# A change to a kernel

A Trainium2 kernel in raw Bass. Each change is traced through the code before it is run; then its result is given, and at the end why.

## The inputs

From the reference program:

~~~python
D_MODEL = 1024
BATCH = 1
SEQ = 512
DEPTH = 1
DEC_BATCH = 8
DEC_SEQ = 8
PAST_LEN = 2048
PAGE_SIZE = 128
A_GROUPS = ((128, 1), (512, 4), (2048, 16))
A_N_GROUPS = 3
A_HEADS = 8
A_HEAD_DIM = 64
A_WIDTH = A_HEADS * A_HEAD_DIM
A_STEPS = 128
A_BLOCK = 128
B_CHUNK = 128
B_GROUPS = 8
B_WIDTH = D_MODEL
B_GROUP_DIM = B_WIDTH // B_GROUPS
MOE_GROUPS = 4
MOE_EXPERTS_PER_GROUP = 4
MOE_EXPERTS = MOE_GROUPS * MOE_EXPERTS_PER_GROUP
MOE_TOP_K = 2
MOE_HIDDEN = 512
EPS = 1e-6
IN_COLS = 3 * A_N_GROUPS * A_WIDTH + 2 * B_WIDTH + 2 * D_MODEL
kernel_name = 'hybrid_dilated_attn_sgu_hmoe_step'
_drawn_inputs = setup_inputs
def setup_inputs(seed: int = 0) -> dict:
    key = jax.random.key(seed)
    ks = iter(jax.random.split(key, 40))
    def nrm(shape, scale):
        return jax.random.normal(next(ks), shape, jnp.float32) * scale
    L, D = DEPTH, D_MODEL
    x_prompt = nrm((BATCH, SEQ, D), 1.0)
    x_sample = nrm((DEC_BATCH, DEC_SEQ, D), 1.0)
    cache_kv_w128 = nrm((L, DEC_BATCH, min(A_GROUPS[0][0], PAST_LEN), 2, A_HEADS, A_HEAD_DIM), 1.0)
    cache_kv_w512 = nrm((L, DEC_BATCH, min(A_GROUPS[1][0], PAST_LEN), 2, A_HEADS, A_HEAD_DIM), 1.0)
    cache_kv_w2048 = nrm((L, DEC_BATCH, min(A_GROUPS[2][0], PAST_LEN), 2, A_HEADS, A_HEAD_DIM), 1.0)
    c_prompt = nrm((BATCH, D), 1.0)
    c_sample = nrm((DEC_BATCH, D), 1.0)
    return {
        'x_prompt': x_prompt,
        'x_sample': x_sample,
        'cache_kv_w128': cache_kv_w128,
        'cache_kv_w512': cache_kv_w512,
        'cache_kv_w2048': cache_kv_w2048,
        'c_prompt': c_prompt,
        'c_sample': c_sample,
        'w_ada': nrm((L, D, 6 * D), 0.5 * D ** -0.5),
        'b_ada': nrm((L, 6 * D), 0.02),
        'norm1_g': 1.0 + nrm((L, D), 0.05),
        'norm2_g': 1.0 + nrm((L, D), 0.05),
        'w_in': nrm((L, D, IN_COLS), D ** -0.5),
        'sgu_ln_g': 1.0 + nrm((L, B_WIDTH), 0.05),
        'sgu_ln_b': nrm((L, B_WIDTH), 0.02),
        'sgu_w': jnp.tril(nrm((L, B_GROUPS, B_CHUNK, B_CHUNK), B_CHUNK ** -0.5)),
        'sgu_b': 1.0 + nrm((L, B_GROUPS, B_CHUNK), 0.1),
        'w_pa': nrm((L, A_WIDTH, D), A_WIDTH ** -0.5),
        'w_pb': nrm((L, B_WIDTH, D), B_WIDTH ** -0.5),
        'w_o': nrm((L, D, D), D ** -0.5),
        'w_route_group': nrm((L, D, MOE_GROUPS), D ** -0.5),
        'b_route_group': nrm((L, MOE_GROUPS), 0.01),
        'w_route_expert': nrm((L, MOE_GROUPS, D, MOE_EXPERTS_PER_GROUP), D ** -0.5),
        'b_route_expert': nrm((L, MOE_GROUPS, MOE_EXPERTS_PER_GROUP), 0.01),
        'w_gate': nrm((L, MOE_EXPERTS, D, MOE_HIDDEN), D ** -0.5),
        'w_up': nrm((L, MOE_EXPERTS, D, MOE_HIDDEN), D ** -0.5),
        'w_down': nrm((L, MOE_EXPERTS, MOE_HIDDEN, D), MOE_HIDDEN ** -0.5),
        'normf_g': 1.0 + nrm((D,), 0.05),
        'w_ada_final': nrm((D, 2 * D), 0.5 * D ** -0.5),
        'b_ada_final': nrm((2 * D,), 0.02),
    }
def setup_inputs(seed=0):
    import zlib
    import numpy as np
    out = dict(_drawn_inputs(seed))
    spreads = {}
    factors = {'cache_kv_w128': 5.943,
     'cache_kv_w512': 2.905,
     'norm2_g': 3.394,
     'sgu_ln_b': 2.753,
     'sgu_b': 4.274,
     'b_route_group': 8.0,
     'b_route_expert': 8.0,
     'cache_kv_w2048': 4.329}
    for name, (base, spread) in spreads.items():
        noise = np.random.default_rng([zlib.crc32(name.encode()), seed]).standard_normal(out[name].shape)
        drawn = base * np.exp(spread * noise) if base else spread * noise
        out[name] = __import__('jax').numpy.asarray(drawn.astype(out[name].dtype))
    for name, factor in factors.items():
        out[name] = (out[name] * factor).astype(out[name].dtype)
    return out
~~~

## The kernel

This version passes the check below. Parts that the changes do not touch are left out, as marked.

~~~python
from contextlib import ExitStack
import numpy as np
import concourse.bass as bass
from concourse import mybir
F32 = mybir.dt.float32
F32R = mybir.dt.float32r
U32 = mybir.dt.uint32
ALU = mybir.AluOpType
ACT = mybir.ActivationFunctionType
AX = mybir.AxisListType
P = 128
D = 1024
KD = D // P
SEQ, NB, NT = 512, 8, 8
NS = NB * NT
TILES = 5
ROWS = [P] * 4 + [NS]
TOK = SEQ + NS
H, DH = 8, 64
AW = H * DH
# ... lines 21 to 23 left out
CH = 512
E_ALL, FF = 16, 512
# ... lines 26 to 29 left out
SLOTS = 4
SLOT = 4096
# ... lines 32 to 35 left out
KEYS = STEPS + NT
KT_SLOTS = 10
QUADS = ((0, 1), (1, 5), (5, 9), (9, 13))
WORK = 14936
OW = AW + 16
# ... lines 41 to 44 left out
    at = 0
# ... lines 46 to 57 left out
    def put(name, rows, a):
        c[:rows, CST[name][0]:CST[name][1]] = a
# ... lines 60 to 115 left out
def copy_keys(tp, KT, kTs, wait_keys_read):
    def copy(eng, unit, b, x):
        u, n = tp.first[f"kt{b}x{x}"], XT * b + x
        dst = KT[:, n % KT_SLOTS, :, :]
# ... lines 120 to 127 left out
        src = tp.bank(u).rearrange("p (k n) -> p k n", k=4)
# ... lines 129 to 133 left out
class Ring:
# ... lines 135 to 137 left out
        self.users, self.first = [], {}
        self.turn, self.at, self.before = list(range(len(banks))), [], []
    def stage(self, name, uses, user):
        self.first[name] = len(self.users)
        self.users += [user] * uses
        for _ in range(uses):
            b = self.turn.pop(0)
            self.turn.append(b)
            earlier = [m for m, used in enumerate(self.at) if used == b]
            self.before.append(earlier[-1] if earlier else None)
            self.at.append(b)
    def rotate(self, turn):
        self.turn = list(turn)
    def bank(self, m):
        return self.banks[self.at[m]]
    def wait_empty(self, pe, m):
        if self.before[m] is not None:
            self.wait_emptied(pe, self.before[m])
    def wait_emptied(self, eng, m):
        user = self.users[m]
        eng.wait_ge(self.emptied[user], self.users[:m + 1].count(user))
    def wait_filled(self, eng, m):
        eng.wait_ge(self.filled, m + 1)
    def done(self, m):
        return self.emptied[self.users[m]]
def build(nc, t, out):
    ctx = ExitStack()
    with ctx:
# ... lines 166 to 171 left out
        MIX0 = HT0 + 2 * KD * TOK
        WK0 = MIX0 + TILES * D
        KEPT0 = WK0 + WORK
        STAT0 = KEPT0 + 768 * 2 + 1536 + 2304
        base = -(-nc.sbuf_base // 32) * 32
        arena = ctx.enter_context(nc.sbuf_tensor("arena", [P, STAT0 + 672], F32))
        cst = ctx.enter_context(nc.sbuf_tensor("cst", [P, CONST_W], F32))
        kept, stat = arena[:, KEPT0:STAT0], arena[:, STAT0:STAT0 + 672]
        psum = ctx.enter_context(nc.psum_tensor("psum", [P, 8, CH], F32))
# ... lines 181 to 191 left out
        def at(start, *shape):
            return shaped(arena[:, start:start + int(np.prod(shape))], shape)
        laid = {}
        def part(start, *shape):
            n = int(np.prod(shape))
            if (start, n) not in laid:
                laid[start, n] = nc.alloc_sbuf_tensor_at(f"part_{start}_{n}", [P, n], F32R, offset=base + 4 * start)
            return shaped(laid[start, n][:, :], shape)
        def parts(start, lo_start, *shape):
            return part(start, *shape), part(lo_start, *shape)
        def slot(n):
            return at((n % SLOTS) * SLOT, SLOT)
        def half_slot(n):
            first = (n % SLOTS) * SLOT
            return at(first, 4, CH), *parts(first + HALF, first, 4, CH)
        hT, hT_lo = parts(HT0, HT0 + KD * TOK, KD, TOK)
        h4_raw = at(HT0, KD, TOK)[:, :, SEQ:TOK]
        h4, h4_lo = parts(KEPT0, KEPT0 + KD * NS, KD, NS)
        mix = at(MIX0, TILES, D)
        mixc = at(MIX0, KD, SEQ)
# ... lines 212 to 218 stand in the diff
        h_raw = shaped(nc.alloc_sbuf_tensor_at("h_raw", [P, KD * TOK], F32, offset=base + 4 * (HT0 + KD * TOK))[:, :], (KD, TOK))
        lng, lnb = at(WK0 + 5120, D), at(WK0 + 6144, D)
        x0 = at(WK0 + 7168, TILES, D)
        obT, obT_lo = parts(WK0, KEPT0, KD, TOK)
        ob4_raw = at(WK0, KD, TOK)[:, :, SEQ:TOK]
# ... lines 224 to 241 left out
        KT = at(MIX0, KT_SLOTS, 4, KEYS)
        om = at(MIX0 + 5440, AW)
        pT01, pT2, pTn = at(MIX0 + 5952, 2, P), at(MIX0 + 6208, 2, P), at(MIX0 + 6464, P)
        ssc = at(MIX0 + 6592, 2, 3, KEYS)
        sbias = at(MIX0 + 7408, 3, KEYS)
# ... lines 247 to 263 stand in the diff
        lgT, fold = kept[:, 1416:1416 + TILES * P], kept[:, 2568:2588]
        hot = [kept[:, a:a + TILES * P].rearrange("p (i n) -> p i n", i=TILES) for a in (0, 3072, 1200)]
        slot_hot = stat[:, 592:595].bitcast(U32)
        ssa, ssb, vara = stat[:, 176:181], stat[:, 181:186], stat[:, 186:191]
        brt = stat[:, 312:332]
# ... lines 269 to 290 left out
        earlier, nth = rt(780, TILES + 1, 16), rt(880, TILES, 16)
# ... lines 292 to 294 left out
        TAIL0 = MOE_SLOTS * SLOT
        xg = at(TAIL0, 2, D)
        yb = at(TAIL0 + 2 * D, 2, D)
        acT, acT_lo = parts(TAIL0 + 4 * D, TAIL0 + 4 * D + CH, 4, P)
# ... lines 299 to 311 stand in the diff
        bns = stat[:, 176:236].rearrange("p (i n) -> p i n", i=TILES)
        mv = stat[:, 240:250].rearrange("p (i n) -> p i n", i=TILES)
        nmin = stat[:, 176:208].rearrange("p (i h) -> p i h", i=4)
# ... lines 315 to 317 left out
        slot_in = [sem(f"slot_in{i}") for i in range(SLOTS)]
        mm_filled, mm_act, mm_dve = sem("mm_filled"), sem("mm_act"), sem("mm_dve")
        tp_filled, tp_act, tp_dve = sem("tp_filled"), sem("tp_act"), sem("tp_dve")
# ... lines 321 to 370 left out
        mm = Ring([psum[:, b, :] for b in range(5)], mm_filled, mm_act, mm_dve)
        ada_bank = psum[:, 5, :]
        tp = Ring([psum[:, b, :] for b in (6, 7, 5)], tp_filled, tp_act, tp_dve)
# ... lines 374 to 404 left out
        for b in range(NB + 2):
# ... lines 406 to 411 left out
            if b >= 2:
                tp.stage(f"ot{b - 2}", 1, "act")
            if b == NB:
                mm.stage("ga0", TILES, "act")
                tp.stage(f"pt{b - 1}", 1, "dve")
# ... lines 417 to 423 stand in the diff
        THIRD_LAST = max(m for m, used in enumerate(tp.at) if used == 2)
        tp.stage("shift", 3, "dve")
        tp.stage("mix", 2, "dve")
        mm.stage("wo", 2 * TILES, "dve")
        Z_ORDER = [z for i in range(TILES + 2) for z in ([(i, 0)] if i < TILES else []) + ([(i - 2, 1)] if i >= 2 else [])]
        tp.stage("z", 2 * TILES, "act")
        mm.stage("lgT", TILES - 1, "act")
# ... lines 431 to 441 left out
        w_in, w_ada, w_adaf = t["w_in"][0], t["w_ada"][0], t["w_ada_final"]
        ADA_COLS = 4 * CH
        ada = [(w_ada, t["b_ada"][0], G) for G in range(3)] + [(w_adaf, t["b_ada_final"], 0)]
        QKV = 3 * 3 * AW
        stream, S0 = [], {}
        slot_last = []
        split = []
        def put(name, last, *srcs):
            S0.setdefault(name, []).extend(range(len(stream), len(stream) + len(srcs)))
            stream.extend(srcs)
            slot_last.extend(last)
            split.extend([False] * len(srcs))
        def put_chunks(name, last, w, js, between=None):
            for j, pair_ in zip(js, last):
                for m, h in zip(pair_, halves(w, j)):
                    put(name, [m], h)
                    split[-1] = True
                if between is not None:
                    put_ada(between, 2, 2)
        def paired(name, j):
            return name != "wo" and (name, j) not in (("v", 0), ("gb", 0))
        def columns_first(name):
            return name[0] == "q" or name in ("gb", "pb", "ga0", "ga1")
# ... lines 465 to 470 stand in the diff
        def quarters(m):
            return [(mm.bank(m)[64 * q:64 * q + NS, 256 * q:256 * q + 256], slice(256 * q, 256 * q + 256)) for q in range(2)]
        ada_at = [[] for _ in ada]
        def put_ada(G, count, together=1):
            w, _, col = ada[G]
# ... lines 476 to 496 left out
        for b in range(NB + 1):
            if b < NB:
                kv_slots(b, 0, [("kt", tp.first[f"kt{b}x{x - 1}"]) for x in (CLS0[2], XT)])
            if b == NB:
                put_chunks("ga0", projected("ga0"), w_in, [QKV // CH + 4])
# ... lines 502 to 508 stand in the diff
        for n, src in enumerate(stream):
            totals[n % SLOTS] += 16 * (len(src) if isinstance(src, list) else 1)
# ... lines 511 to 517 stand in the diff
            if g == 0:
                return ap[:, i * P:(i + 1) * P]
            return ap[:, i:SEQ:4]
# ... lines 521 to 523 left out
        def rounds_of(eng):
            tp.wait_emptied(eng, tp.first["pos"])
            return eng.value_load(rounds_u[0:1, 0:1], min_val=1, max_val=EROWS // CAP)
        def prime(eng, count, *sems):
            for s in sems:
                eng.sem_inc(s, count)
        block = ctx.enter_context(nc.Block())
        def wait_slot_read(eng, n):
            last = slot_last[n]
            if isinstance(last, tuple):
                eng.wait_ge(ada_read if last[0] == "ada" else tp_filled, last[1] + 1)
            else:
                eng.wait_ge(mm_filled, last + 1)
        def wait_samples_read(eng, n):
            if n in lead_of:
                name, j, half = lead_of[n]
                if half == 0:
# ... lines 541 to 546 stand in the diff
            if quad == 3:
                eng.wait_ge(mm_filled, mm.first[f"ss{b}"] + 1)
            else:
                eng.wait_ge(kt_read, 3 * b + quad + 1)
        def store_rows(eng, G):
            eng.wait_ge(ada_out, G + 1)
            for j in range(4):
                r, at_ = 4 * (G - 1) + j, 32 * j
                cols = slice((r % 6) * CH, (r % 6 + 1) * CH)
                eng.dma_start(modp[r // 6:r // 6 + 1, cols], row_a[at_:at_ + 1, :]).then_inc(row_out, 16)
                eng.dma_start(mods[r // 6].rearrange("(b t) n -> b t n", t=NT)[:, :, cols],
                              row_a[at_ + 1:at_ + 9, :].unsqueeze(1).to_broadcast([NB, NT, CH])).then_inc(row_out, 16)
        def load_modulation(eng, norm):
            eng.wait_ge(row_out, 32 * (8, 12)[norm])
            for v, which in enumerate((2, 0, 1)):
                cols = slice(v * D, (v + 1) * D)
                eng.dma_start(mod[:, which, 0, :], modp[norm:norm + 1, cols].partition_broadcast(P)).then_inc(mod_in[norm], 16)
                eng.dma_start(mod[0:NS, which, 1, :], mods[norm, :, cols]).then_inc(mod_in[norm], 16)
        @block.sync
        def _(sp):
            sp.dma_start(x0[:, 0:4, :], t["x_prompt"][0].rearrange("(i p) d -> p i d", p=P)).then_inc(x_in, 16)
            sp.dma_start(x0[0:NS, 4, :], t["x_sample"].rearrange("b t d -> (b t) d")).then_inc(x_in, 16)
            for n, src in enumerate(stream):
                if n >= SLOTS:
                    wait_slot_read(sp, n - SLOTS)
                if split[n]:
                    sp.dma_start(half_slot(n)[0], src).then_inc(slot_in[n % SLOTS], 16)
                else:
                    for part_, a in src if isinstance(src, list) else [(slice(0, src.shape[1]), src)]:
                        dst = slot(n).rearrange("p (k n) -> p k n", n=a.shape[-1])[:, part_, :]
                        sp.dma_start(dst, a).then_inc(slot_in[n % SLOTS], 16)
# ... lines 578 to 580 left out
            def load(w, e, at_, h):
                src = w[bass.ds(e, 1)] if at_ < 4 else w[bass.ds(e, 1), :, h * CH:(h + 1) * CH]
                src = src.rearrange("a (k p) n -> p (a k) n", p=P)
# ... lines 584 to 590 stand in the diff
            for h in range(2):
                load(t["w_down"][0], 0, 4, h)
            sp.wait_ge(mm_filled, mm.first["lgT"] + TILES - 1)
# ... lines 594 to 617 left out
            for i in range(TILES):
                sp.wait_ge(y_done, i + 1)
                dst = out["y_prompt"][i * P:(i + 1) * P, :] if i < 4 else out["y_sample"]
# ... lines 621 to 623 left out
        def _(pool):
# ... lines 625 to 628 left out
            def load_biases(dst, G, signal):
                _, b, col = ada[G]
# ... lines 631 to 672 left out
            for g in range(3):
# ... lines 674 to 695 left out
                for i in range(4):
                    if g == 2 and i == 3:
                        pool.wait_ge(mm_filled, mm.first["s23"] + 2)
# ... lines 699 to 704 left out
            for g in range(3):
                pool.dma_start(oin[:, :, g * OW:(g + 1) * OW], oscr[g].rearrange("(i p) n -> p i n", p=P)).then_inc(oin_in, 16)
            pool.memset(Qm[:, 2048:4112], 0.0).then_inc(q_zero, 1)
            for b in range(NB):
                if b >= 2:
                    pool.wait_ge(mm_filled, mm.first[f"so{b - 2}"] + 1)
# ... lines 711 to 713 left out
            pool.wait_ge(mm_filled, mm.first[f"ss{NB - 1}"] + 1)
# ... lines 715 to 721 left out
            pool.dma_start(brt[:, 0:4], t["b_route_group"].partition_broadcast(P)).then_inc(rt_in, 16)
            pool.dma_start(brt[:, 4:20], t["b_route_expert"].rearrange("a g e -> a (g e)").partition_broadcast(P)).then_inc(rt_in, 16)
            pool.wait_ge(row_out, 32 * 8)
            pool.dma_start(shift9[0:1, :], modp[0:1, D:2 * D]).then_inc(shift_in, 16)
            pool.dma_start(shift9[1:9, :], mods[0].rearrange("(b t) n -> b t n", t=NT)[:, 0, D:2 * D]).then_inc(shift_in, 16)
            tp.wait_filled(pool, tp.first[f"ot{NB - 1}"])
            pool.dma_start(mixc, mixd).then_inc(mix_back, 16)
            pool.dma_start(mix[0:NS, 4, :], mixd4).then_inc(mix_back, 16)
            load_modulation(pool, 0)
            mm.wait_emptied(pool, mm.first["pa"] + 9)
            pool.dma_start(x1[:, 0:4, :], t["x_prompt"][0].rearrange("(i p) d -> p i d", p=P)).then_inc(x1_in, 16)
            pool.dma_start(x1[0:NS, 4, :], t["x_sample"].rearrange("b t d -> (b t) d")).then_inc(x1_in, 16)
            for i in range(TILES):
                pool.wait_ge(h2_done, i + 1)
                pool.dma_start(h2d[i * P:i * P + ROWS[i], :], hrow[0:ROWS[i], i, :]).then_inc(h2_out, 16)
            pool.wait_ge(gain_used, 1)
            pool.dma_start(gain, t["normf_g"].rearrange("(a n) -> a n", a=1).partition_broadcast(P)).then_inc(gain_in, 16)
            pool.wait_ge(h2_out, 16 * TILES)
            for e in range(3):
# ... lines 741 to 743 left out
                pool.indirect_dma_start(xg[:, e % 2, :], None, h2d, bass.IndirectOffsetOnAxis(
                    ap=slot_hot[:, e:e + 1], axis=0), bounds_check=TOK - 1, oob_is_err=False).then_inc(xg_in[e % 2], 16)
# ... lines 746 to 751 left out
            for par in range(2):
                pool.dma_start(yd[2 * TOK + par:2 * TOK + par + 1, :], h2d[par:par + 1, :]).then_inc(y_out[par], 16)
            pool.wait_ge(tok_out, 16 * 2 * TILES)
            pool.wait_ge(y_zeroed, 16 * (2 * TOK // P))
# ... lines 756 to 758 left out
            def fetch(pair_, par, turned, loads):
                row = ((pair_ % PAIRS) * 2 + par) * EROWS + (pair_ // PAIRS) * CAP
                pool.wait_ge(x_filled, turned)
# ... lines 762 to 797 left out
        def _(pe):
            used = [0]
            def slot_wait(n):
                pe.wait_ge(slot_in[n % SLOTS], slot_total[n])
# ... lines 802 to 808 left out
            def half_wait(n):
                pe.wait_ge(lo_done, halves_to[n])
            last_product = [None]
            def three_passes(out_, hi, lo, w_hi, w_lo, start, stop):
                nc.tensor.matmul(out_, hi, w_hi, start=start, stop=False)
                nc.tensor.matmul(out_, hi, w_lo, start=False, stop=False)
                last_product[0] = nc.tensor.matmul(out_, lo, w_hi, start=False, stop=stop)
            def tally(signal):
                last_product[0].then_inc(signal, 1)
# ... lines 818 to 827 left out
            def project(name, lhs, j, g=0, ahead=(None, None), at_=(1, 1), between=None):
                for half in range(2):
                    tiles = range(4) if paired(name, j) else range(TILES)
                    for i in tiles:
                        if i == at_[half] and ahead[half] is not None:
                            samples_product(*ahead[half], 1 - half)
                        half_product(name, lhs, j, g, half, i)
                        if between is not None:
                            between(half, i)
# ... lines 837 to 1044 left out
            def quad_scores(b, quad):
                m = mm.first[f"ss{b}"]
                x0_, x1_ = QUADS[quad]
                g, first, last = (0, 1, 2, 2)[quad], quad < 3, quad != 2
                cols = slice(g * KEYS, (g + 1) * KEYS)
# ... lines 1050 to 1073 left out
            def attend(b):
# ... lines 1075 to 1092 left out
                ins.then_inc(mm_filled, 1)
# ... lines 1094 to 1102 left out
            for b in range(NB + 2):
# ... lines 1104 to 1115 left out
                if b == NB:
                    for half in range(2):
                        samples_product("ga1", 0, h4_raw, half)
                if 2 <= b <= 5:
# ... lines 1120 to 1129 stand in the diff
                if c == 1:
                    u = tp.first["shift"] + 1
                    pe.wait_ge(rt_in, 16 * 7)
                    tp.wait_emptied(pe, u - 1)
                    tp.wait_empty(pe, u)
                    for k in range(KD):
# ... lines 1136 to 1153 stand in the diff
            nc.tensor.matmul(tp.bank(u)[:, 0:20], c_("selmod", 9)[:, 0:P], shift_lg9, start=True, stop=True)
            nc.tensor.matmul(tp.bank(u)[0:NS, 20:40], c_("selmod", 9)[:, P:P + NS], shift_lg9, start=True, stop=True
                             ).then_inc(tp_filled, 1)
            for i in range(TILES):
# ... lines 1158 to 1164 stand in the diff
                if i == 4:
                    tp.wait_emptied(pe, tp.first["mix"] + 1)
                half_product("wo", None, 0, 0, 0, i)
# ... lines 1168 to 1174 left out
            def routed(i):
                n, bank = ROWS[i], ada_bank
                tp.wait_emptied(pe, tp.first["z"] + Z_ORDER.index((i, 1)))
# ... lines 1178 to 1187 left out
                ins.then_inc(mm_filled if i else lgT_filled, 1)
# ... lines 1189 to 1225 left out
            nc.tensor.matmul(tp.bank(m)[:, 0:80], c_("before"), mask.rearrange("p i e -> p (i e)"), start=True, stop=False)
# ... lines 1227 to 1299 left out
            last = rounds * E_ALL
# ... lines 1301 to 1304 left out
            for i in range(TILES):
# ... lines 1306 to 1311 left out
                for c in range(2):
                    u, cols = psum[0:n, LAST_BANKS[i][c], :], slice(c * CH, (c + 1) * CH)
# ... lines 1314 to 1319 left out
        def _(act):
            steps = [0]
            def own(ins):
                steps[0] += 1
                ins.then_inc(act_step, 1)
                act.wait_ge(act_step, steps[0])
            def empty_samples(m, dst, func, scale=1.0):
                mm.wait_filled(act, m)
                for src, cols in quarters(m):
                    ins = nc.scalar.activation(dst[:, cols], src, func, scale=scale)
                ins.then_inc(mm.done(m), 1)
            def empty(ring, m, dst, n, func, scale=1.0, cols=CH, src=None):
                ring.wait_filled(act, m)
                nc.scalar.activation(dst, ring.bank(m)[0:n, 0:cols] if src is None else src, func,
                                     scale=scale).then_inc(ring.done(m), 1)
            parted = [0]
            def split_to(last):
                for n in range(parted[0], min(last + 1, N_SLOTS)):
                    if split[n]:
                        raw, hi, _ = half_slot(n)
                        act.wait_ge(slot_in[n % SLOTS], slot_total[n])
                        nc.scalar.activation(hi, raw, ACT.Copy).then_inc(hi_done, 1)
                    parted[0] = n + 1
            def turn_hi(first, u, n, dst):
                tp.wait_filled(act, first + u)
                nc.scalar.activation(dst, tp.bank(first + u)[:, 0:4 * n].rearrange("p (k n) -> p k n", k=4),
                                     ACT.Copy).then_inc(turned_hi, 1)
            def turn_in(first, u, n, dst):
                m = first + u
                empty(tp, m, dst, P, ACT.Copy, src=tp.bank(m)[:, 0:4 * n].rearrange("p (k n) -> p k n", k=4))
# ... lines 1350 to 1369 left out
            for k in range(KD):
                x = h_raw[:, k, 0:SEQ]
                own(nc.scalar.activation(x, x, ACT.Identity, scale=modT[:, 1, k, 0:1], bias=modT[:, 0, k, 0:1]))
                nc.scalar.activation(hT[:, k, 0:SEQ], x, ACT.Copy).then_inc(h_hi, 1)
# ... lines 1374 to 1376 left out
                    split_to(S0["v"][1])
            split_to(S0["v"][3])
            def empty_tiles(name, j, dst, func, cols, scale=1.0, turned=None):
# ... lines 1380 to 1386 stand in the diff
                        empty(mm, bank_of(name, j, i), dst[0:n, i, cols], n, func, scale)
            for j in range(2):
                split_to(S0["v"][3] + 2 * j)
                empty_tiles("v", j, mix, ACT.Gelu_apprx_tanh, slice(j * CH, (j + 1) * CH))
# ... lines 1391 to 1407 left out
            def copy_q(g):
                empty_samples(bank_of(f"q{g}", 0, 4), qn4[0:NS, :], ACT.Copy, scale=DH ** -0.5)
                for i in range(4):
# ... lines 1411 to 1413 left out
                    dst, src = qT[:, i, :], mm.bank(m)
                    if g:
                        dst, src = dst.rearrange("p (r n) -> p n r", r=4), src.rearrange("p (n r) -> p n r", r=4)
# ... lines 1417 to 1425 left out
            def turned(g, i, keys):
# ... lines 1427 to 1431 left out
            for g in range(3):
# ... lines 1433 to 1451 left out
                    exponentials(*tiles[i])
                if g < 2:
# ... lines 1454 to 1460 stand in the diff
                    split_to(S0["ga0"][1])
                    sigmoid_a(0)
                if b < NB:
                    for x in range(0, XT, 2):
                        key_copy(act, nc.scalar, b, x)
                    if b == 1:
                        act.wait_ge(lse_dif, 1)
                        nc.scalar.activation(fw, fw, ACT.Exp, scale=-1.0).then_inc(lse_exp, 1)
# ... lines 1469 to 1475 stand in the diff
                    act.wait_ge(s_max, b + 1)
                    for g in range(3):
# ... lines 1478 to 1480 left out
                    nc.scalar.activation(sf[:, b % 2, :], sf[:, b % 2, :], ACT.Exp, scale=-1.0).then_inc(s_exp, 1)
                if b == NB:
                    split_to(S0["ga1"][1])
# ... lines 1484 to 1495 stand in the diff
                turn_hi(tp.first["mix"], half, NS, mix4[0][:, 4 * half:4 * half + 4, :])
            split_to(S0["wo"][3])
# ... lines 1498 to 1517 left out
            def logits_out(i):
                dst = lgT[:, i * P:i * P + ROWS[i]]
                if i:
                    empty(mm, mm.first["lgT"] + i - 1, dst, P, ACT.Copy, cols=ROWS[i])
                else:
                    act.wait_ge(lgT_filled, 1)
                    nc.scalar.activation(dst, ada_bank[:, 0:P], ACT.Copy).then_inc(lgT_out, 1)
# ... lines 1525 to 1539 left out
            def high(at_, loads):
                raw, hi, _ = expert_half(at_)
# ... lines 1542 to 1553 left out
            def result(par, done, after, scale=1.0):
                act.wait_ge(y_out[par], after * 16)
                for c, (filled, out_) in enumerate(((y0_filled, y0_out), (y1_filled, y1_out))):
                    act.wait_ge(filled, done + 1)
                    nc.scalar.activation(yb[:, par, c * CH:(c + 1) * CH], psum[:, 5 + c, :], ACT.Copy,
                                         scale=scale).then_inc(out_, 1)
# ... lines 1560 to 1611 left out
        def _(dve):
            steps = [0]
            def own(ins):
                steps[0] += 1
                ins.then_inc(dve_step, 1)
                dve.wait_ge(dve_step, steps[0])
            V = nc.vector
            parted, turned_by_act = [0], [0]
            def split_to(last):
                for n in range(parted[0], min(last + 1, N_SLOTS)):
                    if split[n]:
                        raw, hi, lo = half_slot(n)
                        dve.wait_ge(hi_done, halves_to[n])
                        wait_samples_read(dve, n)
                        V.tensor_tensor(lo, raw, hi, ALU.subtract).then_inc(lo_done, 1)
                    parted[0] = n + 1
            def turn_lo(first, u, n, hi, lo, copies=1):
                turned_by_act[0] += copies
                dve.wait_ge(turned_hi, turned_by_act[0])
                V.tensor_tensor(lo, tp.bank(first + u)[:, 0:4 * n].rearrange("p (k n) -> p k n", k=4), hi,
                                ALU.subtract).then_inc(tp_dve, 1)
# ... lines 1633 to 1830 left out
            def spread_q(b):
                if b >= 2:
                    mm.wait_filled(dve, mm.first[f"ss{b - 2}"])
                for half in range(2):
                    r = slice(64 * half, 64 * half + 64)
                    for quad, g in enumerate((0, 1, 2, 2)):
                        a = b % 2 * 2048 + quad * 512 + half
                        dst = Qm[r, a:a + 520].rearrange("p (j x) -> p j x", x=130)[:, :, 0:P]
                        dst = dst.rearrange("p j (q v y) -> p j v q y", q=4, v=4)[:, :, 0:2, :, 0]
                        src = qTs[r, g, :, b * NT:(b + 1) * NT].rearrange("p j (v q) -> p j v q", v=2)
# ... lines 1841 to 1843 left out
            def place_exponentials(c):
# ... lines 1845 to 1854 left out
                ins.then_inc(tp_dve, 1)
            key_copy = copy_keys(tp, KT, kTs, wait_keys_read)
            own(V.memset(pT2, 0.0))
            tp.wait_emptied(dve, tp.first["qk2"] + TILES)
            own(V.memset(Qm[:, 0:2048], 0.0))
            spread_q(0)
# ... lines 1861 to 1866 stand in the diff
                            place_exponentials(b - 1)
                        key_copy(dve, V, b, x)
                        if 2 <= b <= 5 and x < 10:
# ... lines 1870 to 1875 left out
                    V.tensor_tensor(ssc[:, b % 2, :, :], mm.bank(m)[:, 0:3 * KEYS].rearrange("p (g n) -> p g n", g=3),
                                    sbias, ALU.add).then_inc(mm_dve, 1)
# ... lines 1878 to 1888 left out
                if b < NB:
# ... lines 1890 to 1900 left out
                    V.tensor_tensor(pnew.rearrange("p (g n) -> p g n", g=3), p[:, :, P:KEYS],
                                    f.unsqueeze(2).to_broadcast([P, 3, NT]), ALU.mult).then_inc(pn_ready, 1)
                if b >= 1:
# ... lines 1904 to 1906 left out
                    if c:
                        tp.wait_filled(dve, tp.first[f"ot{c - 1}"])
                    V.tensor_tensor(om, mm.bank(m), c_("dmask"), ALU.mult).then_inc(mm_dve, 1)
                if b == 0:
# ... lines 1911 to 1917 stand in the diff
            dve.wait_ge(mix_back, 32)
            def mix_low(c):
# ... lines 1920 to 1942 stand in the diff
                dve.wait_ge(mod_in[norm], 16 * 6)
                for s in range(2):
# ... lines 1945 to 1951 left out
            V.tensor_copy(shift_lg[0:NS, 4, :], tp.bank(u + 2)[0:NS, 20:40]).then_inc(tp_dve, 1)
# ... lines 1953 to 1964 left out
            def second_norm(i):
# ... lines 1966 to 1968 left out
                tp.wait_filled(dve, tp.first["z"] + Z_ORDER.index((i, 1)))
# ... lines 1970 to 2181 left out
~~~

## The check

Each version is built for the chip and then run in the instruction-level simulator with its race detector on. The run must end, and the outputs must be finite and agree with the reference within bounds. A version can fail by a data race, a semaphore race, a deadlock, NaN or inf, wrong values, a read of memory that it has not written, or a refusal by the build. The simulator fills memory that was never written with NaN and refuses most reads of bytes that still belong to an earlier tile.

## Change 1, to the kernel above

~~~diff
--- before.py
+++ after.py
@@ -212,7 +212,7 @@
         qTs = kept[:, 0:768].rearrange("p (g j n) -> p g j n", g=3, j=4)
         kTs = kept[:, 768:1536].rearrange("p (g j n) -> p g j n", g=3, j=4)
         vs = kept[:, 1536:3072].rearrange("p (g n) -> p g n", g=3)
-        oT = kept[:, 3072:5376].rearrange("p (j n) -> p j n", j=4)
+        oT4 = kept[:, 5120:5376].rearrange("p (j n) -> p j n", j=4)
         mod = at(WK0, 3, 2, D)
         gain_rows, gainT = at(WK0 + 4096, P)[0:KD, :], at(WK0 + 4096 + P, KD)
         modT = at(WK0 + 4096 + P + KD, 2, KD, 9)
@@ -247,17 +247,19 @@
         vnew = at(MIX0 + 7816, 2, AW)
         Qm = at(MIX0 + 8840, 2 * 2048 + 16)
         oin = at(MIX0 + 12960, 4, 3 * OW)
+        oin_parts = part(MIX0 + 12960, 4, 3 * OW)
+        oT, oT_lo = (oin_parts[:, :, OW + n * AW:OW + (n + 1) * AW] for n in range(2))
         pnew = at(MIX0 + 19296, 3 * NT)
         gain = at(WK0 + 6144, D)
-        sga = at(WK0 + 7168, TILES, D)
-        sgac = at(WK0 + 7168, KD, SEQ)
-        x1 = sga
+        x1 = at(WK0 + 7168, TILES, D)
+        sgac = at(KEPT0 + 3072, 4, SEQ), oin[:, :, 0:SEQ]
+        sga4 = at(MIX0 + 19504, CH), at(MIX0 + 12288, CH)
         mixP = [parts(HT0 + half * SLOT, HT0 + half * SLOT + HALF, 4, SEQ) for half in range(2)]
         mix4 = parts(HT0 + 2 * SLOT, HT0 + 2 * SLOT + KD * NS, KD, NS)
         gt_tmp = at(WK0 + 14336, CH)
         hrow = at(MIX0, TILES, D)
         junk = at(KEPT0 + 6 * CH, D)
-        zT, zT_s = at(3 * SLOT, KD, SEQ), at(KEPT0 + 2056, KD, NS)
+        zT, zT_s = at(0, KD, SEQ), at(KEPT0 + 2056, KD, NS)
         shift9, shiftT = kept[0:9, 0:D], kept[:, 1024:1096].rearrange("p (k n) -> p k n", k=KD)
         shift_lg9 = kept[0:9, 1100:1120]
         wrt = kept[:, 1160:1416].rearrange("p (k n) -> p k n", k=KD)
@@ -299,13 +301,15 @@
         sg, ac = at(TAIL0 + 5 * D, CH), at(TAIL0 + 5 * D + CH, CH)
         ahead = [at(WK0 + 12288, 4, CH), at(TAIL0 + 2 * D, 4, CH)]
         xgT, xgT_lo = parts(KEPT0, KEPT0 + 2 * D, 2, KD, P)
+        def expert_place(n):
+            return (n + 1) % SLOTS if n < SLOTS else n
         def expert_half(n):
-            first = n * SLOT
+            first = expert_place(n) * SLOT
             return at(first, 4, CH), *parts(first + HALF, first, 4, CH)
         LAST_BANKS = ((0, 1), (2, 3), (4, 7), (5, 6), (0, 1))
-        yg = at(0, TILES, 2, D)
-        spread = at(TILES * 2 * D, 3, TILES, P)
-        junk_end = at(3 * SLOT, D)
+        yg = at(SLOT, TILES, 2, D)
+        spread = at(SLOT + TILES * 2 * D, 3, TILES, P)
+        junk_end = at(0, D)
         zeros = at(KEPT0 + D, D)
         sgubT, sgubTs = stat[:, 640:648], stat[:, 648:656]
         ss, rs, lnr = stat[:, 152:157], stat[:, 160:165], stat[:, 168:173]
@@ -417,7 +421,7 @@
             if 1 <= b <= NB:
                 mm.stage(f"so{b - 1}", 1, "dve")
             if 2 <= b <= 5:
-                tp.stage(f"o{b - 2}", 1, "act")
+                tp.stage(f"o{b - 2}", 1, "dve")
         mm.stage("ga1", TILES, "act")
         mm.stage("pa", 2 * TILES, "dve")
         tp.rotate((0, 1))
@@ -465,6 +469,8 @@
         def tile_order(name, j):
             return (4, 0, 1, 2, 3) if paired(name, j) else (0, 1, 2, 3, 4)
         def bank_of(name, j, i):
+            if name == "pa":
+                return mm.first[name] + (j if i == 4 else 2 + 4 * j + i)
             return mm.first[name] + TILES * j + tile_order(name, j).index(i)
         def projected(name, n=1):
             return [(bank_of(name, j, 0), mm.first[name] + TILES * j + TILES - 1) for j in range(n)]
@@ -502,7 +508,9 @@
             if b:
                 kv_slots(b - 1, 1, [mm.first[f"so{b - 1}"]] * 2)
         put_chunks("ga1", projected("ga1"), w_in, [QKV // CH + 5])
-        put("pa", [mm.first["pa"] + 9], t["w_pa"][0].rearrange("(j p) n -> p j n", p=P))
+        for c in range(2):
+            put("pa", [bank_of("pa", c, 3)], t["w_pa"][0].rearrange("(j p) n -> p j n", p=P)[:, :, c * CH:(c + 1) * CH])
+            split[-1] = True
         put_chunks("wo", projected("wo", 2), t["w_o"][0], range(2))
         N_SLOTS = len(stream)
         slot_total, totals = [], [0] * SLOTS
@@ -511,7 +519,7 @@
             slot_total.append(totals[n % SLOTS])
         halves_to = [sum(split[:n + 1]) for n in range(N_SLOTS)]
         LEADS = [(name, j, half) for name in sorted(S0, key=lambda a: S0[a][0]) for j in range(len(S0[name]) // 2)
-                 for half in range(2) if split[S0[name][2 * j]] and paired(name, j)]
+                 for half in range(2) if split[S0[name][2 * j]] and paired(name, j) and name != "pa"]
         lead_of = {S0[name][2 * j + half]: (name, j, half) for name, j, half in LEADS}
         leads_to = {unit: sum(half == 0 for _, _, half in LEADS[:n + 1]) for n, unit in enumerate(LEADS)}
         def perm(ap, g, i):
@@ -541,6 +549,8 @@
                     eng.wait_ge(samples_read, leads_to[name, j, half])
                 else:
                     mm.wait_filled(eng, bank_of(name, j, 4))
+            if n in S0["pa"]:
+                mm.wait_filled(eng, bank_of("pa", S0["pa"].index(n), 4))
         def wait_keys_read(eng, n):
             b, x = divmod(n, XT)
             quad = [x < x1_ for _, x1_ in QUADS].index(True)
@@ -584,7 +594,7 @@
                 src = src[:, 4 * h:4 * h + 4, :] if at_ < 4 else src
                 sp.dma_start(expert_half(at_ + h)[0], src).then_inc(half_in[at_ + h], 16)
             for at_ in range(3):
-                last = max(n for n in range(N_SLOTS) if n % SLOTS == at_)
+                last = max(n for n in range(N_SLOTS) if n % SLOTS == expert_place(at_))
                 wait_slot_read(sp, last)
                 load(t[("w_gate", "w_up")[at_ // 2]][0], 0, at_ - at_ % 2, at_ % 2)
             sp.wait_ge(mm_filled, mm.first["wo"] + 2 * TILES)
@@ -1120,10 +1130,21 @@
                     i = b - 2
                     pe.wait_ge(oc_done, i + 1)
                     transposes(tp.first[f"o{i}"], 0, P, [oin[:, i, k * P:(k + 1) * P] for k in range(4)])
-            project("ga1", H_PARTS, 0)
-            slot_wait(S0["pa"][0])
-            tp.wait_emptied(pe, tp.first[f"ot{NB - 1}"])
-            wpa = slot(S0["pa"][0]).rearrange("p (j n) -> p j n", j=4)
+            def branch_samples(half, i):
+                if half == 1 and i in (0, 2):
+                    c = i // 2
+                    m = bank_of("pa", c, 4)
+                    if c == 0:
+                        tp.wait_emptied(pe, tp.first[f"ot{NB - 1}"])
+                    mm.wait_empty(pe, m)
+                    slot_wait(S0["pa"][c])
+                    wpa = half_slot(S0["pa"][c])[0]
+                    for j in range(4):
+                        for out_, cols in quarters(m):
+                            ins = nc.tensor.matmul(out_, oT4[:, j, :], wpa[:, j, cols], start=(j == 0), stop=(j == 3))
+                    ins.then_inc(mm_filled, 1)
+            project("ga1", H_PARTS, 0, between=branch_samples)
+            tp.wait_emptied(pe, tp.first["o3"])
             pe.wait_ge(shift_in, 32)
             transposes(tp.first["shift"], 0, 9, [shift9[:, k * P:(k + 1) * P] for k in range(KD)])
             for c in range(2):
@@ -1136,18 +1157,15 @@
                         ins = nc.tensor.matmul(tp.bank(u)[0:9, 0:20], shiftT[:, k, :], wrt[:, k, 0:20],
                                                start=(k == 0), stop=(k == KD - 1))
                     ins.then_inc(tp_filled, 1)
-                for i in range(TILES):
-                    m = mm.first["pa"] + TILES * c + i
+                half_wait(S0["pa"][c])
+                _, wpa_hi, wpa_lo = half_slot(S0["pa"][c])
+                for i in range(4):
+                    m = bank_of("pa", c, i)
                     mm.wait_empty(pe, m)
                     for j in range(4):
-                        if i < 4:
-                            ins = nc.tensor.matmul(mm.bank(m), wpa[:, j, c * CH + i * P:c * CH + (i + 1) * P],
-                                                   oT[:, j, 0:SEQ], start=(j == 0), stop=(j == 3))
-                        else:
-                            for out_, cols in quarters(m):
-                                ins = nc.tensor.matmul(out_, oT[:, j, SEQ:TOK], wpa[:, j, c * CH:(c + 1) * CH][:, cols],
-                                                       start=(j == 0), stop=(j == 3))
-                    ins.then_inc(mm_filled, 1)
+                        w, o = slice(i * P, (i + 1) * P), slice(j * P, (j + 1) * P)
+                        three_passes(mm.bank(m), wpa_hi[:, j, w], wpa_lo[:, j, w], oT[:, :, o], oT_lo[:, :, o], j == 0, j == 3)
+                    tally(mm_filled)
             u = tp.first["shift"] + 2
             tp.wait_emptied(pe, u - 1)
             tp.wait_empty(pe, u)
@@ -1158,7 +1176,7 @@
                 if i == 0:
                     pe.wait_ge(mix_lo, 1)
                 if i == 1:
-                    mm.wait_emptied(pe, mm.first["pa"] + TILES + 4)
+                    mm.wait_emptied(pe, bank_of("pa", 1, 4))
                     for half in range(2):
                         transposes(tp.first["mix"], half, NS,
                                    [mix[0:NS, 4, (4 * half + k) * P:(4 * half + k + 1) * P] for k in range(4)])
@@ -1380,7 +1398,9 @@
                 for i in tile_order(name, j):
                     n = ROWS[i]
                     if i == 4 and paired(name, j):
-                        empty_samples(bank_of(name, j, 4), dst[0:NS, 4, cols], func, scale)
+                        empty_samples(bank_of(name, j, 4), dst[0:NS, 4, cols] if cols is not None else dst[0:NS, :], func, scale)
+                    elif cols is None:
+                        empty(mm, bank_of(name, j, i), turned[:, i, :], P, func, scale)
                     elif turned is not None and i < 4:
                         empty(mm, bank_of(name, j, i), turned[:, cols.start // P + i, :], P, func, scale)
                     else:
@@ -1454,7 +1474,7 @@
                     copy_q(g + 1)
                 turned(*tiles[3])
             def sigmoid_a(j):
-                empty_tiles(f"ga{j}", 0, sga, ACT.Sigmoid, slice(j * CH, (j + 1) * CH), turned=sgac)
+                empty_tiles(f"ga{j}", 0, sga4[j], ACT.Sigmoid, None, turned=sgac[j])
             tp.wait_emptied(act, tp.first["qk2"] + TILES)
             for b in range(NB + 2):
                 if b == NB:
@@ -1469,7 +1489,7 @@
                 if b >= 2:
                     u = tp.first[f"ot{b - 2}"]
                     tp.wait_filled(act, u)
-                    nc.scalar.activation(oT[:, :, SEQ + (b - 2) * NT:SEQ + (b - 1) * NT],
+                    nc.scalar.activation(oT4[:, :, (b - 2) * NT:(b - 1) * NT],
                                          tp.bank(u)[:, 0:4 * NT].rearrange("p (j n) -> p j n", j=4),
                                          ACT.Copy).then_inc(tp_act, 1)
                 if b < NB:
@@ -1484,12 +1504,12 @@
                 if b == 1:
                     act.wait_ge(row_out, 32 * 12)
                 if 2 <= b <= 5:
-                    turn_in(tp.first[f"o{b - 2}"], 0, P, oT[:, :, (b - 2) * P:(b - 1) * P])
-            split_to(S0["pa"][0])
+                    turn_hi(tp.first[f"o{b - 2}"], 0, P, oT[:, b - 2, :].rearrange("p (k n) -> p k n", k=4))
+            split_to(S0["pa"][1])
             sigmoid_a(1)
             split_to(S0["wo"][1])
             for c in range(2):
-                mm.wait_emptied(act, mm.first["pa"] + TILES * c + 3)
+                mm.wait_emptied(act, bank_of("pa", c, 3))
                 nc.scalar.activation(mixP[c][0], mixc[:, 4 * c:4 * c + 4, :], ACT.Copy).then_inc(mix_hi, 1)
             split_to(S0["wo"][2])
             for half in range(2):
@@ -1861,6 +1881,8 @@
             for b in range(NB + 1):
                 if b == NB:
                     split_to(S0["ga0"][1])
+                if 3 <= b <= 6:
+                    turn_lo(tp.first[f"o{b - 3}"], 0, P, *(x[:, b - 3, :].rearrange("p (k n) -> p k n", k=4) for x in (oT, oT_lo)))
                 if b < NB:
                     for x in range(1, XT, 2):
                         if b and x == PT_AT:
@@ -1911,7 +1933,7 @@
                     group_differences()
                 if b == 1:
                     group_weights()
-            split_to(S0["wo"][1])
+            split_to(S0["pa"][1])
             u = tp.first["shift"]
             tp.wait_filled(dve, u)
             V.tensor_copy(shiftT, tp.bank(u)[:, 0:9 * KD].rearrange("p (k n) -> p k n", k=KD)).then_inc(tp_dve, 1)
@@ -1920,23 +1942,28 @@
                 hi, lo = mixP[c]
                 dve.wait_ge(mix_hi, c + 1)
                 V.tensor_tensor(lo, mixc[:, 4 * c:4 * c + 4, :], hi, ALU.subtract).then_inc(mix_lo, 1)
+            def mixed(c, i):
+                n = ROWS[i]
+                m = bank_of("pa", c, i)
+                s_, x = (sgac[c][:, i, :], mixc[:, 4 * c + i, :]) if i < 4 else (
+                    sga4[c][0:n, :], mix[0:n, i, c * CH:(c + 1) * CH])
+                mm.wait_filled(dve, m)
+                mm.wait_emptied(dve, bank_of(f"ga{c}", 0, i))
+                for src, cols in quarters(m) if i == 4 else [(mm.bank(m), slice(0, CH))]:
+                    ins = V.tensor_tensor(s_[:, cols], src, s_[:, cols], ALU.mult)
+                own(ins)
+                V.tensor_tensor(x, x, s_, ALU.add).then_inc(mm_dve, 1)
             for c in range(2):
-                if c == 1:
-                    tp.wait_filled(dve, u + 1)
-                    V.tensor_tensor(shift_lg9, tp.bank(u + 1)[0:9, 0:20], brt[0:9, :], ALU.add).then_inc(tp_dve, 1)
-                for i in range(TILES):
-                    n = ROWS[i]
-                    m = mm.first["pa"] + TILES * c + i
-                    s_, x = (sgac[:, 4 * c + i, :], mixc[:, 4 * c + i, :]) if i < 4 else (
-                        sga[0:n, i, c * CH:(c + 1) * CH], mix[0:n, i, c * CH:(c + 1) * CH])
-                    mm.wait_filled(dve, m)
-                    mm.wait_emptied(dve, bank_of(f"ga{c}", 0, i))
-                    for src, cols in quarters(m) if i == 4 else [(mm.bank(m), slice(0, CH))]:
-                        ins = V.tensor_tensor(s_[:, cols], src, s_[:, cols], ALU.mult)
-                    own(ins)
-                    V.tensor_tensor(x, x, s_, ALU.add).then_inc(mm_dve, 1)
-                    if c == 1 and i == 0:
-                        mix_low(0)
+                mixed(c, 4)
+            split_to(S0["wo"][1])
+            for i in range(4):
+                mixed(0, i)
+            tp.wait_filled(dve, u + 1)
+            V.tensor_tensor(shift_lg9, tp.bank(u + 1)[0:9, 0:20], brt[0:9, :], ALU.add).then_inc(tp_dve, 1)
+            for i in range(4):
+                mixed(1, i)
+                if i == 0:
+                    mix_low(0)
             mix_low(1)
             def scale_gain(norm):
                 dve.wait_ge(gain_in, 16 * (norm + 2))
~~~

### Trace

1. The hunks in order.
 - Layout: `oT` leaves `kept`; `oT4` is kept 5120..5376. `oT`/`oT_lo` are slices of `oin_parts`. `sgac` and `sga4` become pairs, `x1` keeps its address, `zT` goes to column 0.
 - Experts: `expert_place` rotates slots 0..3; `yg`, `spread`, `junk_end` move.
 - `o{i}` is emptied by "dve". `bank_of("pa")` puts samples first: units 0, 1, then 2+4j+i.
 - `pa` becomes two split slots; LEADS skips it; `wait_samples_read` gains a wait.
 - PE: `branch_samples` runs inside `project("ga1")`; the prompt part uses `three_passes`; the mix wait becomes `bank_of("pa", 1, 4)`.
 - ACT: the `cols is None` form, `oT4` copies, `turn_hi` for o, split points.
 - DVE: `turn_lo` for o at b 3..6, and `mixed(c, i)` reordered.

2. Space. From MIX0, `oin` is 12960..19296 with row pitch 3*528 = 1584. `oT` takes 528..1040 of each row and `oT_lo` 1040..1552, inside the row. `sgac[1]` takes 0..512, disjoint. `sga4[0]` is 19504..20016, and KEPT0 is MIX0+5120+14936 = MIX0+20056. `pnew` ends at 19320. Other users of 19320..20056 are partly left out. `gt_tmp` (19456..19968) overlaps `sga4[0]`; its users are left out.

3. `sga4[1]` is 12288..12800, inside `Qm` (8840..12952). Can ACT overwrite Qm while scores read it? `sigmoid_a(1)` first waits for ga1's sample unit, which PE issues at `b == NB`, after `ss7`. MATMULs complete in program order, as the Trainium skill's TensorE page states, so Qm is finished.

4. Is the o row free before `turn_hi` and `turn_lo` write over groups 1 and 2? PE transposes row i after `pe.wait_ge(oc_done, i + 1)`, and ACT waits for that unit. The combination is left out; by its name `oc_done` follows those reads.

5. tp counts. `o{i}` is staged at b = i+2, after that trip's kt and pt units. DVE empties it at the top of b = i+3, before `key_copy` for that trip: o0 at b=3, o3 at b=6. The `tp_dve` order matches. `turned_hi` goes o0..o3 and then mix on both engines. PE later waits `tp.wait_emptied(pe, tp.first["o3"])`.

6. Slots. With ga0 at x, the stream is ga0 x, x+1; the last values x+2, x+3; ga1 x+4, x+5; pa x+6, x+7; wo x+8..x+11. Formerly wo was x+7..x+10. Every wo half moves one slot on, and zT 3→0, the expert rotation and `yg` at SLOT follow. `yg` ends at 14336 and `spread` at 16256, below 16384. `junk_end` sits in slot 0. The new pa loads need only `so7`, which PE finishes before ga1.

7. Raw pa against lo. `lo` overlays `raw` in `half_slot`. DVE waits `mm.wait_filled(eng, bank_of("pa", ..., 4))` before subtracting, which is meant to keep the raw weights for the samples. Whether the count means that depends on `mm_filled` being raised in unit order.

8. That order needs running by hand. Let G = `mm.first["ga1"]`. `mm.stage("ga1", TILES, "act")` then `mm.stage("pa", ...)` give ga1 units G..G+4 and pa samples G+5, G+6. `tile_order` is (4,0,1,2,3), so tile 4 is G, tile 0 is G+1, tile 1 is G+2, tile 2 is G+3, tile 3 is G+4. `wait_filled` is `eng.wait_ge(self.filled, m + 1)`: one counter for the whole ring.

9. When does a prompt tile raise the counter? `half_product` is left out. `projected` frees the half-0 slot once `bank_of(name, j, 0)` is filled, while all four tiles read that slot in half 0. So tile 0's increment comes in half 1, and each later tile's likewise.

10. Half 1 with the callback:
 - Samples of ga1, issued at `b == NB`: count G+1.
 - Tile 0: G+2.
 - `branch_samples(1, 0)` issues the pa sample product for c=0 and `ins.then_inc(mm_filled, 1)`: G+3.
 - Tile 1: G+4. Tile 2: G+5.
 - `branch_samples(1, 2)`, c=1: G+6.
 - Tile 3: G+7.
 The total is right; the order is not the ring's.

11. Does another wait hold ACT? `sigmoid_a(1)` empties G, then G+1, then G+2 through `empty`, whose only wait is `ring.wait_filled(act, m)`. For tile 1 that is `mm_filled >= G+3`, met by the pa sample product. Tile 1's half-1 products, into G+2's bank, are issued afterwards with nothing holding PE for ACT's read. ACT reads a partial sum while PE writes that bank. The PSUM page says a TensorE write and a ScalarE read of one bank and quadrant are not arbitrated and collide. For tile 2 the wait G+4 is met by tile 1, and for tile 3 the wait G+5 is met by tile 2: the same fault.

12. Could `mm.wait_empty(pe, m)` close it? For pa+0 it waits for G, the earlier user of that bank; for pa+1 it waits for G+1. Neither covers G+2. The waits also do not form a cycle: ACT splits pa and empties G without needing the pa products.

13. Same count, other readers. ga1's second half has `slot_last` G+4, so SP may refill its slot with wo[1] at count G+5, reached after tile 2, while tile 3 still reads it. DVE's wait for pa+0 is G+6, met late by pa+1, harmless. Its wait for pa+1 is G+7, met by tile 3, also late.

14. Remaining places. From pa+2 on, the counts agree again at G+7. `mixed` empties pa+0, pa+1, then 2..9 in ring order. Pool's wait for `pa`+9 covers `sga4[1]`, `sgac[1]` and `oT` before x1 lands. `three_passes` streams `oT[:, :, o]`, 4 tiles of 128 tokens = 512, matching the bank's token order. Its 3-D moving operand beside a 2-D output is the one build doubt; the builder's rule is not printed.

15. The early increments in `branch_samples` are certain in program order, and they leave ACT's reads of ga1 tiles 1..3 unordered with PE's writes. Wrong values could follow, but the race detector should meet the unordered PSUM accesses first. The forecast is a data race on ga1's banks, with the weight slot as a second one.

Verdict before the run: it fails with a data race (chance of passing: 7 in 100).

### Result

The version failed with a data race.

~~~text
PsumBankConflict: PSUM bank conflict (core 0): Activation READ(psum) and the earlier PE WRITE(psum) both use PSUM bank 0, partitions 0-31, and nothing orders them: the earlier instruction is PE instruction #3846 and engine Activation is only synchronized with PE instructions through #3844.
Prior Instruction I-5591 :  PE Matmult out=[dt.float32@psum_set:[[4096, 128], [1, 512]]] in=[dt.float32r@part_20992_4608_50_set+2304:[[4608, 128], [1, 512]], dt.float32r@part_6144_2048_89_set+128:[[2048, 128], [1, 128]]] start_tensor_calc=False stop_tensor_calc=False tile_size=(128, 128) tile_position=(0, 0) 
Current Instruction I-7550 : ACT Activation wait:S[mm_filled]>=161 out=[dt.float32@arena_set+40144:[[51704, 128], [1, 512]]] in=[dt.float32@psum_set:[[4096, 128], [1, 512]], 0, 1, 0] func=ActivationFunctionType.Sigmoid  update:S[mm_act]++1
~~~

## Trying a fix

Steps 10 and 11 found this: Activation I-7550 waits for `mm_filled` >= 161, but `branch_samples` had raised that counter early, so PE #3846, a ga1 product into bank 0, stayed unordered. Issuing both sample products after tile 3 restores the ring's order.

~~~diff
--- before.py
+++ after.py
@@ -1132,6 +1132,5 @@
                     transposes(tp.first[f"o{i}"], 0, P, [oin[:, i, k * P:(k + 1) * P] for k in range(4)])
             def branch_samples(half, i):
-                if half == 1 and i in (0, 2):
-                    c = i // 2
+                for c in range(2) if (half, i) == (1, 3) else ():
                     m = bank_of("pa", c, 4)
                     if c == 0:
~~~

The increments now come as G to G+4, then G+5 and G+6, so ACT's reads, the refill of the ga1 slot and DVE's subtraction each count the right product. `mm.wait_empty` then needs only ga1 units that ACT can already empty, so no cycle appears. Space and totals stay. The remaining risk lies in the moved buffers `zT`, `yg` and `sga4`, whose later users are partly left out. Chance of passing: 77 in 100.

The patched version passed the check.

The run confirms that the version passes with both sample products after tile 3; it was not run on a chip. The patch cures the fault: each `mm_filled` increment again falls in staged order. It gives up the interleaving of the two sample products with `ga1` tiles 1 to 3 and keeps the rest of the change. The same order closes the early refill of the `ga1` weight slot, which no message reported, so no second place needs mending.

## Why change 1 failed

`wait_filled` is `eng.wait_ge(self.filled, m + 1)`, one counter for all units of the ring, so PE must finish units in the order staged. That rule comes from the code. Before the change, every `pa` product came after `project("ga1", H_PARTS, 0)`, as staged. The Trainium skill's PSUM page says that a TensorE write and a ScalarE read of one bank and quadrant are not arbitrated, raise an error and mostly return wrong data. A chip could meet the same collision (not run).

The trace in hindsight. The forecast was right. Steps 10 and 11 decided it, and they hold. The message also bears out step 9's inference, drawn around the left-out `half_product`, that tile 1 still has half-1 products to come. It ends the build doubt of step 14. Steps 4 and 5 rest partly on left-out lines, and step 2 leaves users of `gt_tmp` open. Step 13's refill at G+5 is a real second fault; in the patched version that count is reached by tile 3 itself.

To carry over. When a product is moved between others that share one filled counter, recount the increments in issue order against each unit's `m + 1`, including the waits that free weight slots.
